# A change to a kernel

A Trainium2 kernel in raw Bass. Each change is traced through the code before it is run; then its result is given, and at the end why.

## The inputs

From the reference program:

~~~python
D_MODEL = 1024
BATCH = 1
SEQ = 256
DEPTH = 2
MEM_LEN = 256
D_FF = 2816
LN_EPS = 1e-5
RMS_EPS = 1e-6
ROPE_THETA = 10000.0
DEEPNORM_ALPHA = (2 * DEPTH) ** 0.25
DEEPNORM_BETA = (8 * DEPTH) ** -0.25
Q_BLOCK = 128
NEG_INF = -1e30
N_BRANCHES = 4
GMLP_CHUNK = 128
GMLP_GROUPS = 4
GMLP_WIDTH = 512
GMLP_GROUP_DIM = GMLP_WIDTH // GMLP_GROUPS
CONV_WIDTH = 512
CONV_K = 3
MLA_HEADS = 8
MLA_Q_RANK = 256
MLA_KV_RANK = 128
MLA_NOPE = 64
MLA_ROPE = 32
MLA_V = 64
NSA_HEADS = 8
NSA_KV_GROUPS = 2
NSA_HPG = NSA_HEADS // NSA_KV_GROUPS
NSA_DIM = 64
NSA_KV_WIDTH = NSA_KV_GROUPS * NSA_DIM
CMP_BLOCK = 32
CMP_STRIDE = 16
SLC_BLOCK = 64
SLC_TOPK = 8
WINDOW = 512
XATTN_HEADS = 4
XATTN_DIM = 128
IN_SPLITS = (GMLP_WIDTH, GMLP_WIDTH,
             CONV_WIDTH, CONV_WIDTH, CONV_WIDTH,
             MLA_Q_RANK, MLA_KV_RANK, MLA_ROPE,
             NSA_HEADS * NSA_DIM) + (NSA_KV_WIDTH,) * 6 + (NSA_HEADS * 3,) + (D_MODEL,) * N_BRANCHES
IN_WIDTH = sum(IN_SPLITS)
def setup_inputs(seed=0):
    out = dict(first_inputs(seed))
    for name, value in second_inputs(seed + 1).items():
        if name != "x":
            out[name + "_2"] = value
    return out
def setup_inputs(seed=0):
    import zlib
    import numpy as np
    out = dict(_drawn_inputs(seed))
    spreads = {}
    factors = {'b_in': 5.232,
     'gmlp_ln_g': 8.0,
     'gmlp_ln_b': 8.0,
     'gmlp_bs': 8.0,
     'mla_qnorm_g': 8.0,
     'mla_kvnorm_g': 8.0,
     'nsa_pe_k': 25.384,
     'nsa_pe_v': 8.0,
     'ple_norm_2': 14.339,
     'gla_gate_bias_2': 3.507,
     'gla_head_norm_2': 3.908,
     'lru_conv_b_2': 3.083,
     'lru_ba_2': 64.0,
     'lru_bx_2': 42.167,
     'hgrn_lb_logits_2': 8.0,
     'hgrn_head_norm_2': 2.842}
    for name, (base, spread) in spreads.items():
        noise = np.random.default_rng([zlib.crc32(name.encode()), seed]).standard_normal(out[name].shape)
        drawn = base * np.exp(spread * noise) if base else spread * noise
        out[name] = __import__('jax').numpy.asarray(drawn.astype(out[name].dtype))
    for name, factor in factors.items():
        out[name] = (out[name] * factor).astype(out[name].dtype)
    return out
~~~

## The kernel

This version passes the check below. Parts that the changes do not touch are left out, as marked.

~~~python
from contextlib import ExitStack
import numpy as np
import concourse.bass as bass
from concourse import mybir
P = 128
F32 = mybir.dt.float32
F32R = mybir.dt.float32r
BF16 = mybir.dt.bfloat16
ACT = mybir.ActivationFunctionType
ALU = mybir.AluOpType
AX = mybir.AxisListType
D = 1024
T = 256
DC = D // P
# ... lines 15 to 19 left out
LN_EPS, RMS_EPS = 1e-5, 1e-6
# ... lines 21 to 23 left out
Z_CC, Z_CH, Z_CB, Z_U, Z_N = 18, 22, 26, 30, 34
# ... lines 25 to 40 left out
        return DEPTH * len(ASIDE) + len(ASIDE_GLA) + ASIDE_HGRN.index(name)
    return stage * len(ASIDE) + ASIDE.index(name)
# ... lines 43 to 49 stand in the diff
             + 4 + 4 + 4 + 4)
    second = 2 * ffn + DC + 2
# ... lines 52 to 54 left out
def column_plan():
    plan, at = {}, 0
    sizes = []
    for l in range(DEPTH):
        sizes += [(f"ln{i}_{k}{l}", DC) for i in range(1, 5) for k in "gb"]
        sizes += [(f"b_in{l}", Z_N + Z_GATES), (f"gln_g{l}", 4), (f"gln_b{l}", 4), (f"conv{l}", 12),
                  (f"qn{l}", 2), (f"kvn{l}", 1), (f"pe_k{l}", 32), (f"pe_v{l}", 32)]
        sizes += [(f"ffn_g{l}_{i}", DC) for i in range(2)] + [(f"mix_g{l}", DC), (f"ple_g{l}", DC),
# ... lines 63 to 117 left out
    after = (p[None] > p[:, None]) * NEG
# ... lines 119 to 141 left out
def build_program(nc, stream, small, table, masks, mix_w, mix_b, wcmp, x_in, mem_in, p_in, out):
# ... lines 143 to 146 left out
    with ctx:
# ... lines 148 to 154 left out
        X = sb("X", [P, DC, T])
        XHB = sb("XHB", [P, DC, T + 2], F32R)
        XLB = sb("XLB", [P, DC, T + 2], F32R)
        XH, XL = XHB[:, :, 0:T], XLB[:, :, 0:T]
        W8 = sb("W8", [P, DC, T])
        M = sb("M", [P, DC, T])
        Z = sb("Z", [P, Z_N, T])
        G = sb("G", [P, 2, DC, T])
# ... lines 163 to 177 left out
        S3 = sb("S3", [P, 512])
# ... lines 179 to 194 left out
        Y = ctx.enter_context(nc.psum_tensor("Y", [P, 4, 512], F32))
        R = ctx.enter_context(nc.psum_tensor("R", [P, RING, 512], F32))
        raw_landed = [sem(f"raw_landed{i}") for i in range(RAW)]
        hi_done, lo_done, block_begun = sem("hi_done"), sem("lo_done"), sem("block_begun")
        chunk_ready = sem("chunk_ready")
        bank_taken = [sem(f"bank_taken{i}") for i in range(RING)]
        small_landed, x_landed, wcmp_landed = sem("small_landed"), [sem("x_landed0"), sem("x_landed1")], sem("wcmp_landed")
        x_scaled, x_final, head_ready, head_hi, head_split, head_taken = (sem("x_scaled"), sem("x_final"), sem("head_ready"),
# ... lines 203 to 212 left out
        gelu_arg, gelu_tanh, tanh_done = sem("gelu_arg"), sem("gelu_tanh"), sem("tanh_done")
# ... lines 214 to 230 left out
        def col(name, i=0, k=1):
            a = cols[name][0]
            return SM[:, a + i:a + i + k]
# ... lines 234 to 247 left out
        SQ, RS = Y[:, 3, T:2 * T], Y[:, 3, 0:T]
# ... lines 249 to 268 left out
        def _(sp):
            sp.dma_start(raw[:, 0, :], stream[0]).then_inc(raw_landed[0], 16)
            for h in range(2):
                sp.dma_start(X[:, 4 * h:4 * h + 4, :], x_in[:, 4 * h:4 * h + 4, :]).then_inc(x_landed[h], 16)
# ... lines 273 to 286 left out
        def _(pool):
            pool.memset(ZB[:, :], 0.0).then_inc(pool_const, 1)
            pool.memset(EPS[:, 0:1], LN_EPS).then_inc(pool_const, 1)
            pool.memset(EPS[:, 1:2], RMS_EPS).then_inc(pool_const, 1)
# ... lines 291 to 305 left out
        def _(pe):
# ... lines 307 to 328 left out
            def dense(hi, lo, k_tiles=DC, ready=None, width=T, passed=None):
                s = weights()
                for j in range(8 // k_tiles):
                    o = claim()
                    for k in range(k_tiles):
                        if ready is not None and j == 0:
                            ready(k)
                        a = (j * k_tiles + k) * P
                        three(o[:, 0:width], (slice(None), s, slice(a, a + P)), hi[:, k, :], lo[:, k, :], k == 0,
                              k == k_tiles - 1, begins=j == 0 and k == 0, end=chunk_ready if k == k_tiles - 1 else passed)
            def together(n, hi, lo, ready, width=T, lead=0):
                slots, outs = [], []
                def product(j, k):
                    w = (slice(None), slots[j], slice(k * P, k * P + P))
                    o = outs[j][:, 0:width]
                    i = pe.matmul(o, wh[w], hi[:, k, :], start=k == 0, stop=False, skip_group_check=True)
                    if k == 0 and j == 0:
                        i.then_inc(block_begun, 1)
                    i = pe.matmul(o, wh[w], lo[:, k, :], start=False, stop=False, skip_group_check=True)
                    if k == DC - 1 and j > 0:
                        i.then_inc(block_begun, 1)
                    i = pe.matmul(o, wl[w], hi[:, k, :], start=False, stop=k == DC - 1, skip_group_check=True)
                    if k == DC - 1:
                        i.then_inc(chunk_ready, 1)
                for j in range(n):
                    slots.append(weights())
                    outs.append(claim())
                    for k in range(lead):
                        if j == 0:
                            ready(k)
                        product(j, k)
                for k in range(lead, DC):
                    ready(k)
                    for j in range(n):
                        product(j, k)
# ... lines 364 to 382 left out
            def from_dve(k=1):
                pe.wait_ge(dve_pe, t.up(dve_pe, k))
# ... lines 385 to 388 left out
            def split_ready(k):
# ... lines 390 to 398 left out
            def need(s, k=1):
                pe.wait_ge(s, t.up(s, k))
# ... lines 401 to 403 left out
            def means(wait):
                o = claim()
                for c in range(DC):
                    wait(c)
# ... lines 408 to 453 left out
            def stats(n, wait):
                o = claim()
                for c in range(n[0]):
                    wait(c)
                    i = pe.matmul(o[:, 0:T], ONES, n[1](c), start=c == 0, stop=c == n[0] - 1, skip_group_check=True)
                i.then_inc(chunk_ready, 1)
            def norm(n, src, mean, wait=None, centring=None, scaling=None):
                if mean:
                    stats((n, src), wait)
                if centring is not None:
                    centring()
                stats((n, lambda c: W8[:, c, :]), lambda c: from_act())
                if scaling is not None:
                    scaling()
            def unscaled_six(hi, lo, width):
                together(3, hi, lo, split_ready, width)
                need(sq_added, 3)
                for c in range(2):
                    i = pe.matmul(SQ, ONES, W8[:, c, :], start=c == 0, stop=c == 1, skip_group_check=True)
                i.then_inc(sum_ready, 1)
                for _ in range(2):
                    dense(hi, lo, width=width)
                dense(hi, lo, width=width, passed=piece_read)
# ... lines 477 to 724 left out
            def cross():
# ... lines 726 to 770 left out
                for _ in range(2):
                    dense(BH, BL, k_tiles=4)
                return first
            def gla():
                c = mixer0_chunks()
                base = t.n["chunk"]
# ... lines 777 to 792 stand in the diff
                for j in range(8):
                    three(claim()[:, 0:T], (slice(None), s, slice(j * P, j * P + P)), BH[:, j % 4, :], BL[:, j % 4, :], True, True,
# ... lines 795 to 804 left out
                tokens_major(XH, XL, between=transposed_keys)
                dense(XH, XL)
# ... lines 807 to 845 left out
            def hgrn():
# ... lines 847 to 891 left out
                def aside(c):
# ... lines 893 to 911 left out
                    if c == 11:
                        head_sums(2)
# ... lines 914 to 922 stand in the diff
                evicted(11)
                outer(0)
                for c in range(16):
                    dense(XH, XL)
                    aside(c)
                first = t.n["chunk"]
                together(3, BH, BL, piece_ready)
                for _ in range(DC - 3):
                    dense(BH, BL)
                return first
            pe.wait_ge(pool_const, 5)
            xs = lambda c: X[:, c, :]
# ... lines 935 to 937 left out
            for l in range(DEPTH):
                means(lambda c: from_dve())
                first = mixer(l)
                from_dve()
                dense(BH, BL)
                means(lambda c, f=first: taken(f + c))
                for _ in range(3):
                    dense(BH, BL)
                first = cross()
                ffn("ln", lambda c, f=first: taken(f + c))
                if l + 1 < DEPTH:
                    ffn("ln", lambda c: from_dve())
                else:
# ... lines 951 to 957 stand in the diff
                    pe.wait_ge(p_split, l + 1)
                    for _ in range(2):
                        dense(BH[:, 2:4, :], BL[:, 2:4, :], k_tiles=2)
                norm(DC, None, False, scaling=project)
                together(2, XH, XL, split_ready)
                for c in range(DC - 2):
                    dense(XH, XL)
            norm(DC, None, False)
            assert t.n["block"] == NB, (t.n["block"], NB)
        @block.scalar
        def _(act):
            t = Tally()
            t.n.update(hi=0, chunk=0, begun=1)
            def split_next():
                n = t.n["hi"]
                if t.it is None and n >= NB:
                    return
                act.wait_ge(raw_landed[n % RAW], t.up(("raw", n % RAW), 16))
                if n >= SPLIT:
                    act.wait_ge(block_begun, t.up("begun"))
                t.up("hi")
                act.activation(wh[:, n % SPLIT, :], raw[:, n % RAW, :], ACT.Copy).then_inc(hi_done, 1)
            def step(i):
                i.then_inc(act_step, 1)
                act.wait_ge(act_step, t.up(act_step))
# ... lines 983 to 988 left out
            def from_dve(k=1):
                act.wait_ge(dve_act, t.up(dve_act, k))
            def chunk():
                m = t.n["chunk"]
                act.wait_ge(chunk_ready, t.up("chunk"))
                t.up(("round", m % RING))
                return m, R[:, m % RING, :]
            def skip(k):
                for _ in range(k):
                    m = t.n["chunk"]
                    t.up("chunk")
                    t.up(("round", m % RING))
            def take(i, m, wait=True):
                i.then_inc(bank_taken[m % RING], 1)
                if wait:
                    act.wait_ge(bank_taken[m % RING], t.value(("round", m % RING)))
# ... lines 1005 to 1010 left out
            def need(s, k=1):
                act.wait_ge(s, t.up(s, k))
# ... lines 1013 to 1017 left out
            def piece(c, gain):
                from_dve()
                give_dve(act.activation(XH[:, c, :], X[:, c, :], ACT.Identity, scale=gain(c)))
                if c % 2 == 1:
                    act.activation(flat(W8[:, c - 1:c + 1, :]), flat(X[:, c - 1:c + 1, :]), ACT.Square).then_inc(x_squared, 1)
            def pieces(gain, bias=None, table=True):
                if table:
                    act.preload_act_table_set("natural_log_exp_and_others")
                if bias is not None:
                    give_dve(act.activation(XHB[:, :, T:T + 2], bias.unsqueeze(2).to_broadcast([P, DC, 2]), ACT.Copy))
                for c in range(DC):
                    piece(c, gain)
# ... lines 1030 to 1037 left out
            def late_root(eps, keep=False):
                need(sum_ready)
                step(act.activation(S2[:, 0:T], SQ, ACT.Ln, scale=1.0 / D, bias=EPS[:, eps:eps + 1]))
                give_dve(act.activation(S3[:, 0:T], S2[:, 0:T], ACT.Exp, scale=-0.5))
                if not keep:
                    act.preload_act_table_set("exp_and_others")
            def piece_again(c, src):
                act.wait_ge(piece_read, t.up(piece_read))
                give_dve(act.activation(XH[:, c, :], src, ACT.Copy))
            def last_again(src):
                act.wait_ge(chunk_ready, t.value("chunk"))
                give_dve(act.activation(XH[:, DC - 1, :], src, ACT.Copy))
# ... lines 1050 to 1100 left out
            def norm(n, src, mean, scale, eps, bias, hi, keep=False, squared=None, made=None):
                act.preload_act_table_set("natural_log_exp_and_others")
                if mean:
                    skip(1)
                for c in range(n):
                    from_dve()
                    give_pe(act.activation(W8[:, c, :], src(c), ACT.Square))
                    if squared is not None:
                        squared(c)
                rstd(n, scale, eps)
                if not keep:
                    act.preload_act_table_set("exp_and_others")
                if hi is not None:
                    for c in range(n):
                        from_dve()
                        b = 0.0 if bias is None else bias(c)
                        give_dve(act.activation(hi[:, c, :], W8[:, c, :], ACT.Identity, bias=b))
                        if made is not None:
                            made(c)
# ... lines 1120 to 1149 left out
            def plain(dst, scale=1.0, wait=False):
                m, o = chunk()
                take(act.activation(dst, o[:, 0:T], ACT.Copy, scale=scale), m, wait)
            def mixer(l):
                def z(c):
                    split_next()
                    m, o = chunk()
                    take(act.activation(Z[:, c, :], o[:, 0:T], ACT.Identity, bias=col(f"b_in{l}", c)), m, wait=False)
# ... lines 1158 to 1163 left out
                def root(name, at, scale, eps, sem_):
                    o = ready(name)
                    step(act.activation(S2[:, at:at + T], o[:, 0:T], ACT.Ln, scale=scale, bias=EPS[:, eps:eps + 1]))
                    act.activation(S3[:, at:at + T], S2[:, at:at + T], ACT.Exp, scale=-0.5).then_inc(sem_, 1)
                def up():
# ... lines 1169 to 1171 left out
                    for j in range(4):
                        m, o = chunk()
                        act.activation(KM[0:64, 2 * j, :], o[0:64, 0:T], ACT.Copy)
                        take(act.activation(KM[64:128, 2 * j + 1, :], o[64:128, 0:T], ACT.Copy), m, wait=False)
                    for tt in range(TT):
                        m, o = chunk()
                        take(act.activation(VM[:, tt, :], o, ACT.Copy), m, wait=False)
# ... lines 1179 to 1182 left out
                def aside(c):
# ... lines 1184 to 1191 left out
                    if c == 7:
                        for j in range(3):
                            act.wait_ge(lat_scaled, 3 * l + j + 1)
                            act.activation(BH[:, j, :], W8[:, j, :], ACT.Copy).then_inc(lat_hi, 1)
# ... lines 1196 to 1262 left out
                def gate(b, c):
# ... lines 1264 to 1266 left out
                    take(act.activation(G[:, b % 2, c, :], o[:, 0:T], ACT.Tanh, scale=0.5, bias=NB_IN[:, j:j + 1]), m, wait=False)
# ... lines 1268 to 1298 left out
            def cross(bias):
# ... lines 1300 to 1309 left out
                def shifted(c):
                    need(x_scaled)
                    act.activation(X[:, c, :], X[:, c, :], ACT.Identity, bias=bias(c)).then_inc(x_final, 1)
# ... lines 1313 to 1327 left out
                for tt in range(TT):
                    m, o = chunk()
                    take(act.activation(Z[:, 8 + 2 * tt:10 + 2 * tt, :].rearrange("p a t -> p (a t)"), o, ACT.Copy), m, wait=False)
# ... lines 1331 to 1338 left out
                for _ in range(4):
                    split_next()
                skip(DC)
# ... lines 1342 to 1344 left out
            def gla(after):
                c = mixer0_chunks()
                base = t.n["chunk"]
                def column(z, scale=1.0):
                    split_next()
                    plain(Z[:, z, :], scale)
                def twice(z, second, func, **how):
                    split_next()
# ... lines 1353 to 1368 stand in the diff
                need(lam_abs)
                step(act.activation(LC[:, 3, :], LC[:, 3, :], ACT.Exp, scale=-1.0))
# ... lines 1371 to 1377 left out
                for j in range(2, 4):
                    twice(c["xg"] + j, G[:, 1, 4 + j, :], ACT.Square)
                act.preload_act_table_set("exp_and_others")
                split_next()
                for j in range(8):
                    m, o = chunk()
                    take(act.activation(W8[:, j, :], o[:, 0:T], ACT.Tanh, scale=0.5, bias=LC[:, 1 + j // 4, j % 4:j % 4 + 1]), m,
                         wait=j == 7)
# ... lines 1386 to 1400 left out
                act.activation(g, g, ACT.Tanh, scale=0.7978845608028654 * 0.044715).then_inc(gelu_tanh, 1)
# ... lines 1402 to 1404 left out
                for tt in range(TT):
                    m, o = chunk()
                    take(act.activation(flat(Z[:, 26 + 2 * tt:28 + 2 * tt, :]), o, ACT.Copy), m, wait=False)
# ... lines 1408 to 1424 left out
                for j in range(4):
                    m, o = chunk()
                    act.activation(M[:, 4 + j, :], o[:, 0:T], ACT.Tanh, scale=0.5).then_inc(tanh_done, 1)
# ... lines 1428 to 1433 left out
            def hgrn(after):
# ... lines 1435 to 1437 left out
                def silu_part(c):
# ... lines 1439 to 1442 left out
                    act.activation(W8[:, c % 8, :], o[:, 0:T], ACT.Tanh, scale=0.5).then_inc(tanh_done, 1)
# ... lines 1444 to 1456 left out
                def values(b):
                    for tt in range(TT):
                        m, o = chunk()
                        v = G[:, 1, :, :].rearrange("p (t b c) k -> p t b (c k)", t=2, b=2)[:, tt, b, :]
                        take(act.activation(v, o, ACT.Copy), m, wait=False)
# ... lines 1462 to 1465 left out
                def aside(c):
# ... lines 1467 to 1485 left out
                    if c == 14:
                        act.preload_act_table_set("natural_log_exp_and_others")
# ... lines 1488 to 1499 stand in the diff
                logs(1)
                split_next()
# ... lines 1502 to 1536 left out
            for l in range(DEPTH):
                pieces(lambda c: col(f"ln1_g{l}", c), col(f"ln1_b{l}", 0, DC))
                skip(1)
# ... lines 1540 to 1546 left out
                pieces(lambda c: col(f"ln3_g{l}", c), col(f"ln3_b{l}", 0, DC))
                ffn("ln", eps=0)
                t.up(y_ready, 4)
                if l + 1 < DEPTH:
                    pieces(lambda c: col(f"ln4_g{l}", c), col(f"ln4_b{l}", 0, DC))
                    ffn("ln", eps=0)
                    t.up(y_ready, 4)
                else:
                    norm(DC, xs, True, 1.0 / D, 0, None, None, keep=True)
            for l in range(DEPTH):
                rms = lambda: norm(DC, xs, False, 1.0 / D, 1, None, XH)
# ... lines 1558 to 1564 stand in the diff
                    act.wait_ge(in_landed, t.up(in_landed, 16))
                    give_dve(act.activation(BH[:, 2:4, :], G[:, 0, 0:2, :], ACT.Copy))
                def projected(c):
                    if c % 4 == 0:
                        split_next()
                    plain(M[:, c, :])
                ffn("rms", embed, eps=1)
                t.up(y_ready, 4)
                norm(DC, xs, False, 1.0 / D, 1, None, XH, made=projected)
                m = t.n["chunk"] - 1
                act.wait_ge(bank_taken[m % RING], t.value(("round", m % RING)))
                for c in range(DC):
                    split_next()
                    m, o = chunk()
                    take(act.activation(W8[:, c, :], o[:, 0:T], ACT.Tanh, scale=0.5), m)
                    act.sem_inc(act_dve, 1)
                    t.up(act_dve)
            norm(DC, xs, False, 1.0 / D, 1, None, None)
            for q in range(4):
                act.wait_ge(stored_ready, 2 * q + 2)
                act.dma_start(out[:, 2 * q:2 * q + 2, :], X[:, 2 * q:2 * q + 2, :]).then_inc(out_stored, 16)
            act.wait_ge(out_stored, 64)
        @block.vector
        def _(dve):
            t = Tally()
            t.n.update(chunk=0)
            def step(i):
                i.then_inc(dve_step, 1)
                dve.wait_ge(dve_step, t.up(dve_step))
            def give_act(i):
                i.then_inc(dve_act, 1)
                dve.wait_ge(dve_act, t.up(dve_act))
# ... lines 1597 to 1601 left out
            def chunk():
                m = t.n["chunk"]
                dve.wait_ge(chunk_ready, t.up("chunk"))
                t.up(("round", m % RING))
                return m, R[:, m % RING, :]
            def skip(k):
                for _ in range(k):
                    m = t.n["chunk"]
                    t.up("chunk")
                    t.up(("round", m % RING))
            def take(i, m):
                i.then_inc(bank_taken[m % RING], 1)
                dve.wait_ge(bank_taken[m % RING], t.value(("round", m % RING)))
# ... lines 1615 to 1661 left out
            def ffn(kind, late=None, gain=None, bias=None):
                hidden = {"first": hidden_first, "rms": hidden_rms, "ln": hidden_ln}[kind]
                def scaled(c):
                    step(stt(X[:, c, :], X[:, c, :], gain(c), S3[:, 0:T], ALU.mult, ALU.mult))
                    step(ts_(X[:, c, :], X[:, c, :], bias(c), None, ALU.add))
# ... lines 1667 to 1683 left out
                if late is not None:
                    late()
                hidden(FC - 1)
            def piece_of_x(c, gain):
                from_act()
                give_pe(stt(XL[:, c, :], X[:, c, :], gain(c), XH[:, c, :].bitcast(F32), ALU.mult, ALU.subtract))
                if c in (4, 6, 7):
                    need(x_squared, 2 if c == 4 else 1)
                    w = flat(W8[:, 0:2, :])
                    give(tt_(w, w, flat(W8[:, 2 * (c // 2) - 2 if c < 7 else 6:2 * (c // 2) if c < 7 else 8, :]), ALU.add), sq_added)
            def late_root(eps):
                from_act()
                y, u = S3[:, 0:T], RS
# ... lines 1697 to 1702 stand in the diff
            def entry_ln(gain, bias):
                from_act()
# ... lines 1705 to 1707 left out
                for c in range(DC):
                    i = stt(X[:, c, :], o[:, 0:T], -1.0 / D, X[:, c, :], ALU.mult, ALU.add)
                    if c < DC - 1:
                        give_act(i)
                    else:
                        take(i, m)
                        dve.sem_inc(dve_act, 1)
                        t.up(dve_act)
                    if c > 0:
                        piece_of_x(c - 1, gain)
                piece_of_x(DC - 1, gain)
                late_root(LN_EPS)
# ... lines 1720 to 1727 left out
            def need(s, k=1):
                dve.wait_ge(s, t.up(s, k))
            def give(i, s):
                i.then_inc(s, 1)
                dve.wait_ge(s, t.up(s))
            def roots(stage, j, buffers, o2, gain):
# ... lines 1734 to 1736 left out
                step(stt(o, o, width * RMS_EPS, y, ALU.add, ALU.mult))
# ... lines 1738 to 1740 left out
            def piece_low(j, src):
                need(outs_hi)
                give(tt_(flat(BL[:, 2 * j:2 * j + 2, :]), src, flat(BH[:, 2 * j:2 * j + 2, :]).bitcast(F32), ALU.subtract),
# ... lines 1744 to 1754 stand in the diff
                    take(stt(X[:, c, :], X[:, c, :], alpha, o[:, 0:T], ALU.mult, ALU.add), m)
                    if gain is not None:
                        dve.sem_inc(dve_act, 1)
                        t.up(dve_act)
                        if c > 0:
                            piece_of_x(c - 1, gain)
                if gain is not None:
                    piece_of_x(DC - 1, gain)
            def sharpen(scale, eps):
                from_act()
                m, o = chunk()
                y, u = S3[:, 0:T], o[:, T:2 * T]
                step(stt(u, o[:, 0:T], eps / scale, y, ALU.add, ALU.mult))
                step(stt(u, u, -0.5 * scale, y, ALU.mult, ALU.mult))
                take(stt(y, u, 1.5, y, ALU.add, ALU.mult), m)
            def norm(n, src, mean, scale, eps, gain, bias, hi, lo, between=0, behind=0, made=None):
                if mean:
                    m, o = chunk()
                    for c in range(n):
                        i = stt(src(c), o[:, 0:T], -scale, src(c), ALU.mult, ALU.add)
                        if c < n - 1:
                            give_act(i)
                        else:
                            take(i, m)
                            dve.sem_inc(dve_act, 1)
                            t.up(dve_act)
                skip(between)
                sharpen(scale, eps)
                skip(behind)
                def low(c):
                    from_act()
                    s = W8[:, c, :] if bias is None else src(c)
                    give_pe(tt_(lo[:, c, :], s, hi[:, c, :].bitcast(F32), ALU.subtract))
                for c in range(n):
                    if hi is None and bias is None:
                        i = stt(src(c), src(c), gain(c), S3[:, 0:T], ALU.mult, ALU.mult)
                        i.then_inc(stored_ready, 1)
                        continue
                    i = stt(W8[:, c, :], src(c), gain(c), S3[:, 0:T], ALU.mult, ALU.mult)
                    give_act(i) if hi is not None else step(i)
                    if hi is None:
                        give_act(ts_(src(c), W8[:, c, :], bias(c), None, ALU.add))
                        if c > 0:
                            made(c - 1)
                        continue
                    if bias is not None:
                        step(ts_(src(c), W8[:, c, :], bias(c), None, ALU.add))
                    if c > 0:
                        low(c - 1)
                if hi is not None:
                    low(n - 1)
                elif made is not None:
                    made(n - 1)
# ... lines 1808 to 1855 left out
            def mixer(l):
# ... lines 1857 to 1877 left out
                def scaled(c):
                    m, o = chunk()
                    step(tt_(Z[:, c, :], o[:, 0:T], S3[:, 0:T], ALU.mult))
                    take(tt_(BQ[:, c:c + 1], o[:, T:T + 1], col(f"b_in{l}", c), ALU.add), m)
                    dve.sem_inc(dve_act, 1)
                    t.up(dve_act)
# ... lines 1884 to 2068 left out
            def gla(after):
# ... lines 2070 to 2076 left out
                give(stt(lam_e, col("lam", 0, 4), -1.0, col("lam", 0, 4), ALU.mult, ALU.max), lam_abs)
                ts_(lam, col("lam", 0, 4), 0.0, None, ALU.min)
# ... lines 2079 to 2091 stand in the diff
                dve.wait_ge(aside_taken[n % 4], n // 4 + 1)
                give(stt(e, x, -1.0, x, ALU.mult, ALU.max), gate_abs)
                step(ts_(x, x, 0.0, 1.0 / 16.0, ALU.min, ALU.mult))
                need(lconv_hi)
                give(tt_(BL[:, 0:4, :], Z[:, 22:26, :], BH[:, 0:4, :].bitcast(F32), ALU.subtract), lconv_split)
# ... lines 2097 to 2099 left out
                give(ts_(lam, lam, 4.0, None, ALU.mult), lam_ready)
# ... lines 2101 to 2106 left out
                give(tt_(cum, c8[:, 0, :].unsqueeze(2).to_broadcast([P, 8, 64]), cum, ALU.subtract), cum_ready)
                evicted(c["xg"] + 3)
                xg, g = Z[:, c["xg"]:c["xg"] + 4, :], G[:, 1, 4:8, :]
                give(stt(g, g, 1.0 / 0.044715, xg, ALU.add, ALU.mult), gelu_arg)
                need(cum_exp)
                k = Z[:, c["k"]:c["k"] + 2, :]
                give(tt_(k, k, e, ALU.mult), k_decayed)
                evicted(18)
                w, v, xr, a = W8[:, 0:4, :], W8[:, 4:8, :], Z[:, 22:26, :], G[:, 0, 4:8, :]
                step(stt(xr, v, 1.0, xr, ALU.add, ALU.mult))
                need(lru_a)
                give(stt(w, G[:, 0, 0:4, :], 1.0, w, ALU.add, ALU.mult), lru_var)
                need(gelu_tanh)
                step(stt(g, g, 1.0, xg, ALU.add, ALU.mult))
# ... lines 2121 to 2131 left out
                need(lru_sqrt)
                step(stt(xr, xr, 0.5, w, ALU.mult, ALU.mult))
# ... lines 2134 to 2140 stand in the diff
                    take(stt(Z[:, c["g"] + j, :], M[:, 4 + j, :], 1.0, o[:, 0:T], ALU.add, ALU.mult), m)
                def heads(j):
                    o2 = flat(O[:, 2 * j:2 * j + 2, :])
                    give(tt_(o2, o2, flat(Z[:, c["g"] + 2 * j:c["g"] + 2 * j + 2, :]), ALU.mult), outs_scaled)
                def scanned(j):
                    v = slice(2 * j, 2 * j + 2)
                    give(stt(flat(Z[:, 18 + 2 * j:20 + 2 * j, :]), flat(G[:, 1, v, :]), 0.5, flat(g[:, v, :]), ALU.mult, ALU.mult),
# ... lines 2148 to 2165 left out
            def hgrn(after):
# ... lines 2167 to 2170 left out
                ts_(gain, col("hg_hn"), 0.25, None, ALU.mult)
                l0, l1 = col("lb0", 0, DC), col("lb1", 0, DC)
# ... lines 2173 to 2178 stand in the diff
                step(tt_(LB[:, 0, :], LB[:, 0, :], LB[:, 2, :], ALU.mult))
                step(stt(LB[:, 1, :], LB[:, 1, :], 0.5, LB[:, 2, :], ALU.mult, ALU.mult))
                step(tt_(LB[:, 0, :], LB[:, 0, :], LB[:, 1, :], ALU.add))
                step(ts_(LB[:, 2, :], LB[:, 1, :], -1.0, None, ALU.mult))
                for c in range(DC):
                    evicted(c)
                    th = Z[:, 8 + c, :]
                    ts_(W8[:, c, :], th, LB[:, 1, c:c + 1], LB[:, 0, c:c + 1], ALU.mult, ALU.add)
                    step(ts_(th, th, LB[:, 2, c:c + 1], LB[:, 1, c:c + 1], ALU.mult, ALU.add))
                    if c % 4 == 3:
                        v = W8[:, c - 3:c + 1, :]
                        give(ts_(v, v, 2.0 ** -64, None, ALU.max), f_bounded)
                for b in range(2):
                    need(f_logged)
                    for c in range(4 * b, 4 * b + 4):
                        i = dve.tensor_tensor_scan(Z[:, 24 + c, :], tab("reset"), W8[:, c, :], 0.0, ALU.mult, ALU.add)
# ... lines 2195 to 2198 left out
                    give(tt_(cum, tot.unsqueeze(2).to_broadcast([P, 16, 64]), cum, ALU.subtract), cum_ready)
                for b in range(2):
# ... lines 2201 to 2207 stand in the diff
                        ready_of("hgrn", f"o{j - 2}")
                    for n in range(4):
# ... lines 2210 to 2220 left out
                def silu(c):
# ... lines 2222 to 2224 left out
                    take(stt(dst, W8[:, c % 8, :], 1.0, o[:, 0:T], ALU.add, ALU.mult), m)
                o2 = lambda j: flat(Z[:, 24 + 2 * j:26 + 2 * j, :])
                def product(j):
                    give(tt_(o2(j), o2(j), flat(Z[:, 16 + 2 * j:18 + 2 * j, :]), ALU.mult), outs_scaled)
# ... lines 2229 to 2267 left out
            for l in range(DEPTH):
# ... lines 2269 to 2278 left out
                skip(1)
# ... lines 2280 to 2286 left out
                else:
                    norm(DC, xs, True, 1.0 / D, LN_EPS, lambda c: col(f"ln4_g{l}", c), lambda c: col(f"ln4_b{l}", c), None, None,
                         made=lambda c: piece_of_x(c, lambda c: col("ffn_g0_0", c)))
            for l in range(DEPTH):
                if l > 0:
                    for c in range(DC):
                        piece_of_x(c, lambda c: col(f"ffn_g{l}_0", c))
                def rms(gain, behind=0):
                    norm(DC, xs, False, 1.0 / D, RMS_EPS, lambda c: col(gain, c), None, XH, XL, behind=behind)
                def embed():
                    from_act()
                    i = tt_(BL[:, 2:4, :], G[:, 0, 0:2, :], BH[:, 2:4, :].bitcast(F32), ALU.subtract)
                    i.then_inc(p_split, 1)
# ... lines 2300 to 2307 stand in the diff
                add_y(1.0, give_act)
                rms(f"ple_g{l}", behind=8)
                for c in range(DC):
                    skip(1)
                    from_act()
                    step(stt(M[:, c, :], W8[:, c, :], 1.0, M[:, c, :], ALU.add, ALU.mult))
                    give_act(stt(X[:, c, :], M[:, c, :], 0.5, X[:, c, :], ALU.mult, ALU.add))
            norm(DC, xs, False, 1.0 / D, RMS_EPS, lambda c: col("final_g", c), None, None, None)
# ... lines 2316 to 2332 left out
def chunk_blocks(w):
    k, n = w.shape
    t = w.reshape(k // P, P, n // P, P).transpose(2, 0, 1, 3).reshape(-1, 8, P, P)
    return t.transpose(0, 2, 1, 3).reshape(-1, P, 1024)
# ... lines 2337 to 2346 left out
def pack_stream(a):
    parts = []
    for l in range(DEPTH):
# ... lines 2350 to 2358 left out
        parts.append(chunk_blocks(a["mla_wuq"][l][:, idx]))
        kv = a["mla_wukv"][l].reshape(P, 8, 2, 64).transpose(0, 2, 1, 3).reshape(1, P, 1024)
        parts += [kv, zb[Z_UP + 1:]]
        gates = w[:, Z_N * P:]
        half = 2 * D
        parts += [chunk_blocks(gates[:, :half]), chunk_blocks(a["gmlp_wout"][l]), chunk_blocks(a["conv_wout"][l]),
                  chunk_blocks(gates[:, half:]), chunk_blocks(a["mla_wout"][l])]
        rows = np.concatenate([np.r_[64 * c:64 * c + 64, 64 * (4 + c):64 * (4 + c) + 64] for c in range(4)])
        parts += [chunk_blocks(a["nsa_wout"][l][rows]), chunk_blocks(a["w_o"][l])]
        parts += [chunk_blocks(a["xattn_wk"][l]), chunk_blocks(a["xattn_wq"][l]), token_blocks(a["xattn_wv"][l]),
                  chunk_blocks(a["xattn_wo"][l])]
        parts.append(ffn_blocks(a["ffn2_w1"][l], a["ffn2_w3"][l], a["ffn2_w2"][l]))
    for l in range(DEPTH):
        for i in range(2):
            parts.append(ffn_blocks(a["ffn_w1_2"][l, i], a["ffn_w3_2"][l, i], a["ffn_w2_2"][l, i]))
            if i:
                parts += [chunk_blocks(a["ple_proj_2"][l]), chunk_blocks(a["ple_gate_2"][l])]
            elif l == 0:
                w = a["m0_w_in_2"][0]
# ... lines 2378 to 2384 stand in the diff
                    tiles[4 * n:4 * n + 4, :64, :64] = g[0::2]
                    tiles[4 * n:4 * n + 4, 64:, 64:] = g[1::2]
                wo = a["m0_w_out_2"][0].reshape(DC, P, D)[[4, 5, 6, 7, 0, 2, 1, 3]].reshape(D, D)
                parts += [fm[:11], tiles.transpose(1, 0, 2).reshape(1, P, 1024), token_blocks(part(512, 512)), fm[11:],
                          chunk_blocks(wo)]
            else:
                w = a["m1_w_in_2"][0]
                parts += [chunk_blocks(w[:, D:2 * D]), token_blocks(w[:, 2 * D:2 * D + 512]), token_blocks(w[:, 2 * D + 512:3 * D]),
                          chunk_blocks(w[:, :D]), chunk_blocks(w[:, 3 * D:]), chunk_blocks(a["m1_w_out_2"][0])]
    return np.concatenate(parts)
def pack_small(a):
# ... lines 2396 to 2400 left out
    dup = lambda v: np.concatenate([v, v])
    for l in range(DEPTH):
        for i in range(1, 5):
            for k in "gb":
                put(f"ln{i}_{k}{l}", a[f"ln{i}_{k}"][l])
# ... lines 2406 to 2450 left out
~~~

## The check

Each version is built for the chip and then run in the instruction-level simulator with its race detector on. The run must end, and the outputs must be finite and agree with the reference within bounds. A version can fail by a data race, a semaphore race, a deadlock, NaN or inf, wrong values, a read of memory that it has not written, or a refusal by the build. The simulator fills memory that was never written with NaN and refuses most reads of bytes that still belong to an earlier tile.

## Change 1, to the kernel above

~~~diff
--- before.py
+++ after.py
@@ -43,7 +43,7 @@
 def z_chunk(base, c):
     return base + c + (UP_CHUNKS if c > Z_UP else 0)
 def mixer0_chunks():
-    return dict(xr=0, lr=4, k=5, xg=7, q=11, g=13)
+    return dict(lr=0, k=1, xr=3, xg=7, q=11, g=13)
 def count_blocks():
     ffn = 3 * FC
     first = (2 * ffn + Z_N + 3 + Z_GATES + 4 * 4 + DC
@@ -777,16 +777,15 @@
                 spare = lambda name: spare_of("gla", name)
                 def evicted(m):
                     pe.wait_ge(bank_taken[(base + m) % RING], (base + m) // RING + 1)
+                unscaled_six(XH, XL, T)
                 together(3, XH, XL, split_ready)
-                for _ in range(3):
-                    dense(XH, XL)
                 evicted(c["lr"])
                 gu, o = cols["gate_up"][0], spare("gate")
                 for j in range(2):
                     i = pe.matmul(o[:, j * T:j * T + T], SM[0:16, gu + j * P:gu + j * P + P], Z[0:16, c["lr"], :], start=True,
                                   stop=True, skip_group_check=True)
                 i.then_inc(aside_ready, 1)
-                for _ in range(5):
+                for _ in range(2):
                     dense(XH, XL)
                 need(lconv_split)
                 s = weights()
@@ -914,9 +913,8 @@
                         read(3)
                     if c == 13:
                         head_sums(3)
-                together(3, XH, XL, split_ready)
-                for _ in range(5):
-                    dense(XH, XL)
+                unscaled_six(XH, XL, T)
+                together(2, XH, XL, split_ready)
                 tokens_major(XH, XL)
                 tokens_major(XH, XL, between=first_keys)
                 evicted(9)
@@ -951,7 +949,6 @@
                     norm(DC, xs, True, lambda c: from_dve())
             for l in range(DEPTH):
                 ffn("rms")
-                norm(DC, None, False)
                 gla() if l == 0 else hgrn()
                 ffn("rms", lead=6)
                 def project():
@@ -1353,16 +1350,21 @@
                     m, o = chunk()
                     act.activation(Z[:, z, :], o[:, 0:T], ACT.Copy)
                     take(act.activation(second, o[:, 0:T], func, **how), m, wait=False)
-                for j in range(4):
+                late_root(1)
+                skip(6)
+                for _ in range(5):
                     split_next()
-                    skip(1)
-                column(c["lr"])
-                column(c["k"])
-                split_next()
+                for j in range(DC - 1):
+                    need(x_scaled)
+                    piece_again(j, W8[:, j, :])
+                need(x_scaled)
+                last_again(W8[:, DC - 1, :])
+                split_next()
+                split_next()
+                skip(1)
                 o = ready_of("gla", "gate")
                 act.activation(Z[:, 18, :], o[:, 0:T], ACT.Identity, bias=col("gate_b", 0))
                 took_of(act.activation(Z[:, 19, :], o[:, T:2 * T], ACT.Identity, bias=col("gate_b", 1)), "gla", "gate")
-                plain(Z[:, c["k"] + 1, :])
                 act.preload_act_table_set("natural_log_exp_and_others")
                 for j in range(2):
                     twice(c["xg"] + j, G[:, 1, 4 + j, :], ACT.Square)
@@ -1488,12 +1490,34 @@
                         roots("hgrn", 2, ROOTS_H)
                         roots("hgrn", 3, ROOTS_H)
                         act.preload_act_table_set("exp_and_others")
+                def forget(c):
+                    m, o = chunk()
+                    take(act.activation(Z[:, 8 + c, :], o[:, 0:T], ACT.Tanh, scale=0.5), m, wait=False)
+                late_root(1)
                 need(lb_shifted)
                 act.activation(LB[:, 0:2, :], LB[:, 0:2, :], ACT.Exp).then_inc(lb_exp, 1)
-                for c in range(8):
+                split_next()
+                split_next()
+                for c in range(3):
+                    from_dve()
+                    forget(c)
+                split_next()
+                split_next()
+                for c in range(3, 5):
+                    from_dve()
+                    forget(c)
+                split_next()
+                for c in range(DC - 1):
+                    need(x_scaled)
+                    piece_again(c, W8[:, c, :])
+                from_dve()
+                forget(5)
+                need(x_scaled)
+                last_again(W8[:, DC - 1, :])
+                split_next()
+                for c in range(6, 8):
                     split_next()
-                    m, o = chunk()
-                    take(act.activation(Z[:, 8 + c, :], o[:, 0:T], ACT.Tanh, scale=0.5), m, wait=False)
+                    forget(c)
                 act.preload_act_table_set("natural_log_exp_and_others")
                 logs(0)
                 split_next()
@@ -1558,7 +1582,7 @@
                 pieces(lambda c: col(f"ffn_g{l}_0", c), table=l > 0)
                 ffn("rms", eps=1)
                 t.up(y_ready, 4)
-                rms()
+                pieces(lambda c: col(f"mix_g{l}", c))
                 (gla if l == 0 else hgrn)(lambda c: col(f"ffn_g{l}_1", c))
                 act.dma_start(G[:, 0, 0:2, :], p_in[l]).then_inc(in_landed, 16)
                 def embed():
@@ -1697,6 +1721,10 @@
                 step(stt(u, SQ, D * eps, y, ALU.add, ALU.mult))
                 step(stt(u, u, -0.5 / D, y, ALU.mult, ALU.mult))
                 step(stt(y, u, 1.5, y, ALU.add, ALU.mult))
+            def scaled_again(gain):
+                step(dve.tensor_copy(RS, S3[:, 0:T]))
+                for c in range(DC):
+                    give(stt(W8[:, c, :], X[:, c, :], col(gain, c), RS, ALU.mult, ALU.mult), x_scaled)
             def low_again(c, src):
                 from_act()
                 give_pe(tt_(XL[:, c, :], src, XH[:, c, :].bitcast(F32), ALU.subtract))
@@ -1744,11 +1772,15 @@
                      outs_split)
             def ybank(c):
                 return Y[:, c // 2, (c % 2) * T:(c % 2) * T + T]
-            def add_y(alpha, give):
+            def add_y(alpha, give, gain=None):
                 for c in range(DC):
                     if c % 2 == 0:
                         dve.wait_ge(y_ready, t.up(y_ready))
                     give(stt(X[:, c, :], X[:, c, :], alpha, ybank(c), ALU.mult, ALU.add))
+                    if gain is not None and c > 0:
+                        piece_of_x(c - 1, gain)
+                if gain is not None:
+                    piece_of_x(DC - 1, gain)
             def add_chunks(alpha, gain=None):
                 for c in range(DC):
                     m, o = chunk()
@@ -2079,13 +2111,28 @@
                 ts_(half_a, col("lru_ba", 0, 4), 0.5, None, ALU.mult)
                 ts_(half_x, col("lru_bx", 0, 4), 0.5, None, ALU.mult)
                 step(ts_(gain[:, 0:1], col("gla_hn"), 0.5, None, ALU.mult))
-                for j in range(4):
+                def conv(j):
                     m, x = chunk()
                     y = Z[:, 22 + j, :]
+                    if j < 3:
+                        step(tt_(x[:, 0:T], x[:, 0:T], S3[:, 0:T], ALU.mult))
                     step(ts_(y, x[:, 0:T], col("lconv", 12 + j), col("lconv_b", j), ALU.mult, ALU.add))
                     for d in range(1, 4):
                         i = stt(y[:, d:T], x[:, 0:T - d], col("lconv", 4 * (3 - d) + j), y[:, d:T], ALU.mult, ALU.add)
                         take(i, m) if d == 3 else step(i)
+                late_root(RMS_EPS)
+                for z in (c["lr"], c["k"], c["k"] + 1):
+                    m, o = chunk()
+                    take(tt_(Z[:, z, :], o[:, 0:T], S3[:, 0:T], ALU.mult), m)
+                scaled_again("mix_g0")
+                conv(0)
+                conv(1)
+                for j in range(4):
+                    low_again(j, W8[:, j, :])
+                conv(2)
+                for j in range(4, DC):
+                    low_again(j, W8[:, j, :])
+                conv(3)
                 dve.sem_inc(lconv_done, 1)
                 x, e = Z[:, 18:20, :], Z[:, 20:22, :]
                 n = aside_number("gla", "gate")
@@ -2134,7 +2181,7 @@
                 for j in range(4):
                     i = dve.tensor_tensor_scan(G[:, 1, j, :], a[:, j, :], xr[:, j, :], 0.0, ALU.mult, ALU.add)
                 step(i)
-                skip(c["g"] + 6)
+                skip(c["g"] + 3)
                 def gate(j):
                     need(tanh_done)
                     m, o = chunk()
@@ -2173,6 +2220,19 @@
                 step(tt_(LB[:, 2, :], l0, l1, ALU.max))
                 tt_(LB[:, 0, :], l1, LB[:, 2, :], ALU.subtract)
                 give(tt_(LB[:, 1, :], l0, LB[:, 2, :], ALU.subtract), lb_shifted)
+                late_root(RMS_EPS)
+                def scaled(c):
+                    m, o = chunk()
+                    give_act(tt_(o[:, 0:T], o[:, 0:T], S3[:, 0:T], ALU.mult))
+                for c in range(3):
+                    scaled(c)
+                scaled_again("mix_g1")
+                scaled(3)
+                scaled(4)
+                for c in range(DC - 1):
+                    low_again(c, W8[:, c, :])
+                scaled(5)
+                low_again(DC - 1, W8[:, DC - 1, :])
                 need(lb_exp)
                 step(tt_(LB[:, 2, :], LB[:, 0, :], LB[:, 1, :], ALU.add))
                 step(dve.reciprocal(LB[:, 2, :], LB[:, 2, :]))
@@ -2201,7 +2261,7 @@
                     need(cum_exp)
                     k = Z[:, 8 + 4 * b:12 + 4 * b, :]
                     give(tt_(k, k, Z[:, 24 + 4 * b:28 + 4 * b, :], ALU.mult), k_decayed)
-                skip(12)
+                skip(6)
                 def states(j):
                     S = flat(M[:, 4 * (j % 2):4 * (j % 2) + 4, :])
                     if j >= 2:
@@ -2300,8 +2360,7 @@
                     dve.wait_ge(p_split, l + 1)
                 late_root(RMS_EPS)
                 ffn("rms")
-                add_y(1.0, give_act)
-                rms(f"mix_g{l}")
+                add_y(1.0, give_act, lambda c: col(f"mix_g{l}", c))
                 (gla if l == 0 else hgrn)(lambda c: col(f"ffn_g{l}_1", c))
                 late_root(RMS_EPS)
                 ffn("rms", embed)
@@ -2378,7 +2437,7 @@
                 part = lambda s, n, w=w: w[:, s:s + n]
                 lr = columns_of(w, np.r_[1536:1552, [-1] * 112])
                 gates = [part(1024 + P * h, P) for h in (0, 2, 1, 3)]
-                fm = chunk_blocks(np.concatenate([part(1552, 512), lr, part(256, 256), part(2064, 512), part(0, 256)] + gates, 1))
+                fm = chunk_blocks(np.concatenate([lr, part(256, 256), part(1552, 512), part(2064, 512), part(0, 256)] + gates, 1))
                 tiles = np.zeros((8, P, P), w.dtype)
                 for n, name in enumerate(("lru_wa_2", "lru_wx_2")):
                     g = a[name][0]
~~~

### Trace

1. Hunks in order.
 - `mixer0_chunks`: lr 0, k 1, xr 3; xg, q and g keep their numbers.
 - PE `gla`: `unscaled_six` + `together(3)`, gate aside, then two `dense` (was five).
 - PE `hgrn`: `unscaled_six` + `together(2)`.
 - PE layer loop: `norm(DC, None, False)` removed.
 - ACT `gla`: `late_root(1)`, `skip(6)`, five splits, seven `piece_again`, `last_again`, two splits, `skip(1)`.
 - ACT `hgrn`: `late_root(1)`, `forget` interleaved with splits and pieces.
 - ACT loop: `pieces(mix_g)` replaces `rms()`.
 - DVE: `scaled_again` (RS, W8, x_scaled); `add_y` gains pieces; `gla` gets `conv(j)` and three `tt_` evictions into Z; skips become `c["g"] + 3` and 6.
 - Host: column order of `fm`.

2. Stream and products. `fm` is now lr, k(2), xr(4), xg(4), q(2), gates(4): chunks 0, 1-2, 3-6, 7-10, 11-12, 13-16, as the dict says. `fm[:11]` still ends at xg. PE makes 6 + 3 + 2 = 11 products before the tiles, formerly 3 + 3 + 5. In hgrn 6 + 2 = 8, formerly 3 + 5. The block count holds.

3. Chunk tallies. The removed stats chunk goes from all three engines: PE `norm`, ACT `rms()`, DVE `rms(...)`. In gla ACT formerly passed 4 skips, lr, k, k+1 = 7; now 6 + 1 = 7. DVE formerly consumed 4 and skipped 19 = 23; now 3 + 4 and 16 = 23. In hgrn DVE formerly skipped 12; now 6 consumed and 6 skipped. ACT still has eight `forget` calls. All agree.

4. Handshakes at entry. `add_y` issues eight `give_act`, and ACT `pieces` does eight `from_dve` and eight `give_dve`, met by eight `from_act` in `piece_of_x`. Its `give_pe` calls are the eight that `together`'s `split_ready` reads. x_squared: ACT raises it at c = 1, 3, 5, 7; DVE needs 2 + 1 + 1 = 4. sq_added: three gives, `need(sq_added, 3)`. Does PE overwrite Y bank 3 with SQ while `ybank(6)` or `ybank(7)` is unread? The third sq_added comes in `piece_of_x(7)`, after both reads. Closed.

5. Does ACT overwrite XH or W8 while the FFN still reads them? The first `give_act` follows `dve.wait_ge(y_ready, ...)`, the end of an output bank's accumulation. The FFN's body is left out, but an output cannot finish before its last hidden chunk, whose XH products precede it; the Trainium skill says matmuls complete in program order.

6. Second split. The sixth product is `dense(..., passed=piece_read)`: seven increments for k = 0..6, and chunk_ready at k = 7. ACT waits piece_read seven times, then `last_again` waits `chunk_ready >= t.value("chunk")`. In gla the tally after `skip(6)` is base + 6, the sixth product. In hgrn `forget(5)` has run first, so again base + 6. XH[:, c] is rewritten only after its last reader. XL[:, c] is rewritten in `low_again` after `from_act`, which follows that copy. PE's second `split_ready` set takes those eight gives. x_scaled: eight gives, 7 + 1 needs.

7. W8. Are the squares still being read when `scaled_again` writes? PE reads W8[0:2] before sum_ready, ACT needs sum_ready, DVE needs ACT's S3. Later writers: ACT's tanh into W8 in gla waits on tile chunks behind PE's `split_ready`, after `low_again(7)`. In hgrn `ts_(W8[:, c, :]...)` is DVE itself, after `from_act` for each copy. Ordered.

8. Operands. `step(dve.tensor_copy(RS, S3...))` writes fp32 PSUM; `stt(W8, X, col, RS)` has one PSUM tensor input; the in-place `tt_(x, x, S3)` has one too. The Trainium skill on PSUM allows one PSUM tensor input and 4-byte writes. RS shares a bank with SQ; ACT's SQ read ends before `from_act`. Could PE write that bank during RS reads? The gate aside, whichever Y bank it takes, follows `together(3)`, hence `low_again(7)`, hence all of `scaled_again`.

9. Values. Chunks 0-5 hold W·(gain·X); each must get rstd once. gla: lr, k, k+1 by `tt_` with S3; xr 0-2 by `if j < 3`; xr 3 is chunk 6, from the scaled XH. hgrn: `scaled(0..5)`, chunks 6 and 7 from scaled XH. S3 is refined by `late_root(RMS_EPS)` first. ACT uses eps index 1, which `pool.memset(EPS[:, 1:2], RMS_EPS)` fills. Consistent.

10. Gla deadlock check. R has at most four banks, as Y takes four of eight; take RING = 4. Chunks 4, 5, 6 need banks of 0, 1, 2: DVE takes those right after `late_root`. Chunks 7 and 8 need 3 and 4: `conv(0)`, `conv(1)`, both before `low_again(0)`. Chunk 9 needs 5, `conv(2)`, which waits on ACT pieces 0-3, which wait on product 5 and on x_scaled, given before `conv(0)`. Chunk 10 needs `conv(3)`, chunk 6. No cycle.

11. Weight splits, gla. SPLIT and the lead are left out. The begun tally lets ACT lead by SPLIT - 1; with 4 and 3, the first three blocks exist before `late_root`. Five splits reach index 7, needing block 4 begun, which has bank 0. After `last_again` index 8 needs block 5; now PE holds weights 6, 7, 8. Index 9 needs block 6 begun, possible as all low pieces are due. Totals 5 + 2 = 7, as before.

12. Splits, hgrn. Two reach index 4 (block 1 begun); `forget(0..2)` follow `scaled(0..2)`. Two more reach 6 (block 3 begun, its bank free). `forget(3,4)`, one more to 7: enough for `together(2)` on 6 and 7. Chunks 6, 7 need 2 and 3 taken: done. DVE's order scaled(5), `low_again(7)` mirrors ACT's `forget(5)`, `last_again`. Index 8, 9, 10 need blocks 5, 6, 7 begun. Total 8, as before. LB: lb_shifted is given before DVE `late_root`, so ACT's need cannot stall; lb_exp is needed after.

13. Z ownership. Z[0:3] is now written by DVE for lr and k. PE's gate product waits `evicted(c["lr"])`, raised by that `take`. The k multiply is DVE's own, after a waited `take`. Whether an unprinted line uses Z[0:3] as scratch in gla cannot be seen.

14. Weighing. No printed line shows a failure. The riskiest access is the rewrite of XH/XL under product 5, closed by `act.wait_ge(piece_read, ...)` and `last_again`. What remains is hidden: the split lead on entry and fixed Z indices. The forecast is a pass.

Verdict before the run: it passes the check (chance of passing: 80 in 100).

### Result

The version passed the check. It also gave the right result on a Trainium2 chip.

## Why change 1 passed

A near version failed with a data race:

~~~text
PsumBankConflict: PSUM bank conflict (core 0): DVE READ(R) and the earlier Activation READ(R) both use PSUM bank 7, partitions 0-31, and nothing orders them: the earlier instruction is Activation instruction #1549 and engine DVE is only synchronized with Activation instructions through #1546.
Prior Instruction I-19380 : ACT Activation wait:S[chunk_ready]>=532 out=[dt.float32@M_set+1792:[[2048, 128], [1, 256]]] in=[dt.float32@R_set+1536:[[2048, 128], [1, 256]], 0, 0.5, 0] func=ActivationFunctionType.Tanh  update:S[tanh_done]++1
[cut]
~~~

From that version to this one:

~~~diff
--- before.py
+++ after.py
@@ -2182,5 +2182,5 @@
                     i = dve.tensor_tensor_scan(G[:, 1, j, :], a[:, j, :], xr[:, j, :], 0.0, ALU.mult, ALU.add)
                 step(i)
-                skip(c["g"] + 6)
+                skip(c["g"] + 3)
                 def gate(j):
                     need(tanh_done)
~~~

The place where the near version broke is the count by which DVE reaches the gla gate chunks. `chunk()` picks its bank from DVE's own tally, `R[:, m % RING, :]`, and waits only for `chunk_ready`. DVE used to take 4 chunks and skip 13 + 6 = 19, reaching base + 23. The change makes it take 3 (lr, k, k+1) and 4 in `conv`, so `skip(c["g"] + 3)` passes 16: 3 + 4 + 16 = 23 again.

The near version kept `+ 6`, giving 26. Its `gate(0)` then paired the first `tanh_done` with the fourth gate's chunk. The message fits: the ACT read is the Tanh into `M_set+1792`, and 1792 / 256 = 7, so j = 3; `R_set+1536` is slot 3. DVE was ordered only through #1546, three before #1549, which matches one `tanh_done` of four. The DVE instruction is cut, so `gate(0)` as its name is likely.

With 16, `need(tanh_done)` covers ACT's read of the very bank that `gate(j)` reads. The deciding rule comes from code and message: the semaphore count waited for must cover the other engine's read of the same chunk. The Trainium skill on PSUM says that two engines' reads of one bank and quadrant collide too.

The trace in hindsight. The forecast was right. Step 3 decided it: its recount, 4 + 19 = 23 before and 3 + 4 + 16 = 23 now, is the fact on which the near version fails, though the trace did not follow it to `gate(j)` and `tanh_done`. Steps 5 and 13 rested on left-out lines, steps 10 and 12 on an assumed RING of 4, and steps 11 and 12 on an assumed SPLIT of 4; step 8 argued for whichever Y bank the gate aside takes. The pass settles the doubts of steps 5 and 13 for this run in the simulator. The message's slot 3 in bank 7 fits the assumed four-slot ring after Y's four banks. The correct output on the chip is a separate run.

To carry over. When a change makes an engine consume ring chunks it used to skip, recount its tally up to the next chunk it reads. Then check that the semaphore count waited for there covers the other engine's read, if there is one, of that same chunk.
